# Ordering of in-place multiplies and of the split first reload in a hand-synchronised triple-buffered GEGLU kernel

A Trainium2 kernel in Tile, reviewed for correctness before it was run.

## The reference

~~~python
import numpy as np
from scipy.special import erf
def setup_inputs():
    batch, seq, dim = (32, 512, 2048)
    return {'x': np.random.randn(batch, seq, dim).astype(np.float32)}
def reference(x: np.ndarray) -> np.ndarray:
    half_dim = x.shape[-1] // 2
    x1, x2 = (x[..., :half_dim].copy(), x[..., half_dim:].copy())
    gelu_x1 = 0.5 * x1 * (1 + erf(x1 / np.sqrt(2)))
    return (gelu_x1 * x2).astype(np.float32)
import numpy as _np_drawn
_drawn = setup_inputs
def setup_inputs():
    _np_drawn.random.seed(182683824)
    return _drawn()
~~~

## The kernel before

This version failed with a data race:

~~~text
RaceCondition: Single-core race (core 0)
WRITE(x0_tile) without proper synchronization with prior op READ(x0_tile) which is DVE instruction #1, but this WRITE is only synchronized with DVE instructions through #0.
Prior Instruction I-90 : DVE TensorTensor wait:S[gelu_done]>=1 out=[dt.float32@x0_tile_set:[[16384, 128], [1, 2048]]] in=[dt.float32@x0_tile_set:[[16384, 128], [2048, 2], [1, 1024]], dt.float32@x0_tile_set+1024:[[16384, 128], [2048, 2], [1, 1024]]] op=AluOpType.mult  update:S[mul_done]++1
Current Instruction I-93 : DVE TensorTensor wait:S[gelu_done]>=2 out=[dt.float32@x0_tile_set+2048:[[16384, 128], [1, 2048]]] in=[dt.float32@x0_tile_set+4096:[[16384, 128], [2048, 2], [1, 1024]], dt.float32@x0_tile_set+5120:[[16384, 128], [2048, 2], [1, 1024]]] op=AluOpType.mult  update:S[mul_done]++1
~~~

~~~python
from contextlib import ExitStack
import concourse.bass as bass
import concourse.tile as tile
from concourse import bass_utils, mybir
from concourse._compat import with_exitstack
GELU = mybir.ActivationFunctionType.Gelu
@with_exitstack
def kernel_body(
    ctx: ExitStack,
    tc: tile.TileContext,
    x: bass.AP,
    out: bass.AP,
):
    nc = tc.nc
    P = nc.NUM_PARTITIONS
    x_flat = x.flatten_outer_dims()
    out_flat = out.flatten_outer_dims()
    n_rows, dim = x_flat.shape
    half = dim // 2
    R = 8
    x_t = x_flat.rearrange("(n p r) d -> n p r d", p=P, r=R)
    o_t = out_flat.rearrange("(n p r) d -> n p r d", p=P, r=R)
    n_tiles = x_t.shape[0]
    B = 3
    x_bufs = [nc.alloc_sbuf_tensor(f"x{k}_tile", [P, R, dim], x.dtype) for k in range(B)]
    o_bufs = [
        x_bufs[k][:, : R // 2, :].rearrange("p r (h d) -> p (r h) d", h=2) for k in range(B)
    ]
    first = [nc.alloc_semaphore(f"first{j}") for j in range(2)]
    ready = [nc.alloc_semaphore(f"ready{k}") for k in range(B)]
    late = nc.alloc_semaphore("late")
    gelu_done = nc.alloc_semaphore("gelu_done")
    mul_done = nc.alloc_semaphore("mul_done")
    tail_stored = nc.alloc_semaphore("tail_stored")
    n = {sem.name: 0 for sem in [*first, *ready, late, gelu_done, mul_done, tail_stored]}
    def counted(ins, sem, by):
        ins.then_inc(sem, by)
        n[sem.name] += by
    def load(i, rows, sem):
        ins = nc.sync.dma_start(out=x_bufs[i % B][:, rows, :], in_=x_t[i][:, rows, :])
        counted(ins, sem, 16)
        return ins
    def store(queue, i, rows, sem):
        queue.wait_ge(mul_done, n[mul_done.name])
        counted(
            queue.dma_start(out=o_t[i][:, rows, :], in_=o_bufs[i % B][:, rows, :]), sem, 16
        )
    for ins in (
        load(0, slice(0, 4), first[0]),
        load(0, slice(4, 8), first[1]),
        load(1, slice(0, 8), ready[1]),
        load(2, slice(0, 8), ready[2]),
    ):
        tc.no_tile_sem_insts.add(ins.ins.name)
    tc.close()
    tc.compile()
    for i in range(n_tiles):
        k = i % B
        last = i == n_tiles - 1
        pieces = i == 0 or last
        steps = ((0, 2), (2, 4), (4, 8)) if pieces else ((0, 5), (5, 8))
        for lo, hi in steps:
            rows = slice(lo, hi)
            if i == 0 and lo % 4 == 0:
                nc.scalar.wait_ge(first[lo // 4], 16)
            elif lo == 0:
                nc.scalar.wait_ge(ready[k], n[ready[k].name])
            if i == B and lo == 5:
                nc.scalar.wait_ge(late, 16)
            counted(
                nc.scalar.activation(
                    out=x_bufs[k][:, rows, :half], in_=x_bufs[k][:, rows, :half], func=GELU
                ),
                gelu_done,
                1,
            )
            nc.vector.wait_ge(gelu_done, n[gelu_done.name])
            counted(
                nc.vector.tensor_mul(
                    out=o_bufs[k][:, rows, :],
                    in0=x_bufs[k][:, rows, :half],
                    in1=x_bufs[k][:, rows, half:],
                ),
                mul_done,
                1,
            )
            if pieces and hi % 4 == 0:
                if last:
                    store(nc.sync, i, slice(hi - 4, hi), tail_stored)
                else:
                    store(nc.scalar, i, slice(hi - 4, hi), ready[k])
        if not pieces:
            if i == n_tiles - 2:
                store(nc.sync, i, slice(0, R), tail_stored)
            else:
                store(nc.scalar, i, slice(0, R), ready[k])
        if i == 0:
            nc.sync.wait_ge(mul_done, n[mul_done.name])
            load(B, slice(4, R), late)
        if i + B < n_tiles:
            nc.sync.wait_ge(ready[k], n[ready[k].name])
            load(i + B, slice(0, 4 if i == 0 else R), ready[k])
    nc.scalar.drain()
    for sem in (*first, *ready, late):
        nc.scalar.sem_clear(sem)
    nc.vector.drain()
    nc.vector.sem_clear(gelu_done)
    nc.sync.sem_clear(mul_done)
    nc.sync.wait_ge(tail_stored, n[tail_stored.name]).then_inc(
        tail_stored, -n[tail_stored.name]
    )
_INS = ['x']
_OUTS = [((32, 512, 1024), 'float32')]
def kernel(**inputs):
    import numpy as _np
    import concourse.bacc as _bacc
    import concourse.tile as _tile
    from concourse import mybir as _mybir
    from concourse.bass_utils import run_bass_kernel_spmd as _run
    nc = _bacc.Bacc("TRN2", target_bir_lowering=False, num_devices=1)
    arrays, args = {}, []
    for name in _INS:
        a = _np.ascontiguousarray(inputs[name])
        if a.dtype.kind in "iu":
            a = a.astype(_np.int64)
        arrays[f"in_{name}_dram"] = a
        args.append(nc.dram_tensor(f"in_{name}_dram", a.shape, _mybir.dt.from_np(a.dtype), kind="ExternalInput").ap())
    for i, (shape, dtype) in enumerate(_OUTS):
        dt = _mybir.dt.from_np(_np.dtype(dtype))
        args.append(nc.dram_tensor(f"out_{i}_dram", shape, dt, kind="ExternalOutput").ap())
    with _tile.TileContext(nc) as tc:
        kernel_body(tc, *args)
    r = _run(nc, [arrays], core_ids=[0])
    got = tuple(r.results[0][f"out_{i}_dram"] for i in range(len(_OUTS)))
    return got[0]
~~~

## The change

The kernel computes gelu(x1) * x2 over 16 tiles of 1024 rows. It uses three 64 KiB-per-partition input buffers and packs each product into the first four rows of its own input buffer, so no separate output buffers are needed. The change makes each later multiply of a tile wait for the previous multiply to complete, because its output lands on rows that the previous one read. It also moves the wait for the separately loaded upper half of tile 3 ahead of that tile's first activation, whose five rows reach into that half.

~~~diff
--- before.py
+++ after.py
@@ -64,17 +64,19 @@
             if i == 0 and lo % 4 == 0:
                 nc.scalar.wait_ge(first[lo // 4], 16)
             elif lo == 0:
                 nc.scalar.wait_ge(ready[k], n[ready[k].name])
-            if i == B and lo == 5:
+            if i == B and lo == 0:
                 nc.scalar.wait_ge(late, 16)
             counted(
                 nc.scalar.activation(
                     out=x_bufs[k][:, rows, :half], in_=x_bufs[k][:, rows, :half], func=GELU
                 ),
                 gelu_done,
                 1,
             )
+            if lo:
+                nc.vector.wait_ge(mul_done, n[mul_done.name])
             nc.vector.wait_ge(gelu_done, n[gelu_done.name])
             counted(
                 nc.vector.tensor_mul(
                     out=o_bufs[k][:, rows, :],
~~~

## The check

The check is the build for the chip, then a run in the instruction-level simulator with its race detector on. The run must end, and the outputs must be finite and agree with the reference within bounds. The ways it can end:

A. it passes
B. a data race: two accesses to the same memory (SBUF, PSUM or DRAM) that nothing orders, a PSUM bank conflict among them
C. a semaphore race: a wait that different increments can meet, or an increment or clear that is not ordered with a wait and can change what the wait sees
D. deadlock or hang: instructions wait on each other for ever, whether the build finds the cycle, the simulator stops, or the run times out
E. NaN or inf turns up in an output or on the way
F. wrong values: finite, but they differ from the reference by more than the check allows
G. a read of memory that was never written or still holds another tile's data, or an access out of bounds
H. the build refuses the kernel: no space, an operand or instruction that the hardware rules do not allow, or a check of the builder such as low-precision accumulation
I. the chip stops the program with an error

## The review, before the run

**Reported race, multiply against multiply.** Output row j occupies elements 1024j to 1024j+1023 of a partition, and input row r starts at 2048r.
- In tile 0, step (2,4) writes elements 2048–4095, which step (0,2) read. Step (4,8) writes 4096–8191, which step (2,4) read.
- In middle tiles, step (5,8) writes 5120–8191, inside the 0–10239 that step (0,5) read.
- `nc.vector.wait_ge(mul_done, n[mul_done.name])` runs before the current multiply is counted, so it names exactly the previous one. The order is closed and cannot deadlock.
- With `lo == 0` the buffer differs from the previous tile's. The multiply three tiles back is ordered through store, reload, activation and `gelu_done`.

**Overlap inside one multiply.** Writes at 1024r+c never run ahead of reads at 2048r+c. By the Trainium skill's VectorE page, fp32 `tensor_tensor` stays in 1× mode, so one ascending stream is safe.

**Split reload of tile 3.**
- `load(B, slice(4, R), late)` follows a sync wait for `mul_done` 3. Rows 4–7 are not part of `o_bufs[0]`, so pending stores do not touch them.
- Rows 0–3 are reloaded after `ready[0]` reaches 32, when both stores have landed.
- Tile 3 waits for `ready[0]` 48 and now `late` 16 before rows 0–4. The old `lo == 5` wait came after the first activation, whose rows include row 4. This is closed.

**Activation and loads.** Each activation works in place on rows that no running multiply writes. The second halves that `in1` reads arrive under the load wait that precedes the activation, and reach the vector engine through `gelu_done`.

**Stores.** Tile 0 and tile 15 half-stores read 0–4095 while the last multiply writes 4096–8191, so they are disjoint. Each store waits on `mul_done`.

**Counts.** `ready[1]` goes 16 (load 1), 32 (store 1), 48 (load 4), and so on; each wait takes the full running count. `tail_stored` collects 16 + 32 = 48 and is awaited at 48.

**Clears that hold.**
- `mul_done` is cleared by sync after sync waited for the last multiply. The scalar waits and the new vector waits all precede that multiply.
- `gelu_done` is cleared by its only waiter.
- `first` and `late` were awaited by the scalar engine that clears them.
- `ready[0]` and `ready[2]` end with the loads of tiles 15 and 14, both awaited by scalar.

**Least trusted place: `ready[1]` at the tail.** With `B = 3`, tiles 13, 14 and 15 have no successor, yet only `i == n_tiles - 2` and `last` store on `tail_stored`.
- Tile 13 takes `store(nc.scalar, i, slice(0, R), ready[k])` with k = 1.
- `if i + B < n_tiles` is false for 13 (16 < 16), so sync never waits for that increment. No later line does either.
- Scalar then runs `nc.scalar.drain()` and `nc.scalar.sem_clear(sem)` on `ready[1]`.
- A drain on scalar waits for the engine, and the DMA completes separately; the Trainium skill's DMA page gives the completion semaphore as the only ordering.
- So the +16 of store 13 is unordered with the clear. It could land afterwards and leave the semaphore non-zero, and the program could end with that store unobserved.
- In simulated time the store probably lands first, since load 15 and two more tiles of activations follow, so values should be right. A detector that judges by ordering can still reject it.

**Space, numerics.** Three buffers take 192 KiB of about 208 KiB usable. Everything is fp32 with a direct Gelu. The previous version already built and simulated.

Chances: A 0.40, B 0.06, C 0.46, D 0.02, E 0.01, F 0.02, G 0.01, H 0.01, I 0.01.

Forecast: C

## The result

The version failed with a semaphore race.

~~~text
SemaphoreRace: Activation (I-293) clears semaphore 103:ready1 from 160 to 0 but is not ordered after these increments of it, which may then land after it:
  Activation (I-262) (incremented it to 160)
~~~

## The repair

A later version passed the same check. Against the failing version:

~~~diff
--- before.py
+++ after.py
@@ -103,6 +103,8 @@
             nc.sync.wait_ge(ready[k], n[ready[k].name])
             load(i + B, slice(0, 4 if i == 0 else R), ready[k])
     nc.scalar.drain()
+    for sem in ready:
+        nc.scalar.wait_ge(sem, n[sem.name])
     for sem in (*first, *ready, late):
         nc.scalar.sem_clear(sem)
     nc.vector.drain()
~~~

## Why

The fault sits at the tail, in lines the change did not touch. Every store that is not routed to `tail_stored` increments `ready[k]`, through `store(nc.scalar, i, slice(0, R), ready[k])` or its half-tile form. In the body of the loop that increment is awaited before the rows that the store reads are reloaded, by `nc.sync.wait_ge(ready[k], n[ready[k].name])`. That wait stands under `if i + B < n_tiles`.

There are 32 · 512 = 16384 rows and 1024 rows per tile, so `n_tiles` is 16. With `B = 3`, tiles 13, 14 and 15 get no such wait. The code sends tile 14 (`if i == n_tiles - 2`) and tile 15 (`if last`) to `tail_stored`, which sync awaits at the end. Tile 13 falls between the two rules. Its store still goes to `ready[1]`, and nothing waits for it.

The counts give the tool's figure. Buffer 1 holds tiles 1, 4, 7, 10 and 13: five loads and five stores, each adding 16, so 160 in all. The scalar engine's last wait on `ready[1]` is the load wait of tile 13, at 144. The increment from 144 to 160 is therefore tile 13's store, issued from the scalar queue. This matches "Activation (I-262) (incremented it to 160)".

Scalar then runs `nc.scalar.drain()` and `nc.scalar.sem_clear(sem)`. Issue order on one engine does not make the DMA complete before the clear, and the drain waits for the engine, not for the transfer. The detector therefore reports that the increment "may then land after" the clear. Its "from 160 to 0" says that in this run the value was already 160 when the clear came. The objection is to the missing order, not to an observed late arrival.

The repair adds `nc.scalar.wait_ge(sem, n[sem.name])` for each semaphore in `ready`, on the engine that clears them and before the clear. For `ready[1]` it waits for 160, which only the complete last store can bring about. This is a cure, since the clear now really follows the increment. The output store of tile 13 is also awaited, where before it was not.

For `ready[0]` and `ready[2]` the added waits are redundant by count. Their last increments are the loads of tiles 15 and 14, at 176 and 144, and scalar already waited for those values at the start of those tiles. A wait on `ready[1]` alone, or routing tile 13's store to `tail_stored`, should also do (both not run).

The multiply wait on `mul_done` and the earlier wait on `late` have nothing to do with this message. The passing version keeps both and differs from the failing one only in the two added lines, so the data race first reported is gone there.

The evidence leaves two things open. The earlier version contains the same unordered clear, but its run stopped on the data race; whether it would have been rejected for the clear was not run. Nor does any run show whether moving the `late` wait was needed by itself.

## On a chip

It could do harm on a chip if the store finished after the clear: `ready[1]` would be left above zero, and a later execution that found that value could pass its first wait on `ready[1]` before the load had landed. The Trainium skill's page on DMA supports this, stating that a DMA's engines add to its semaphore independently as their data lands and that the semaphore must be 0 at its first DMA use. How often the store would be that late, and whether anything resets the semaphore between executions, is not shown; in the simulated run the count was already complete.

## The review in hindsight

The review forecast C and named the exact increment. The deciding step was to list the tiles without a successor and check each store against a later wait: "With `B = 3`, tiles 13, 14 and 15 have no successor, yet only `i == n_tiles - 2` and `last` store on `tail_stored`." It then refused to accept `nc.scalar.drain()` as an order for the DMA. It also kept apart the likely timing and the missing order, saying the store probably lands first and that a detector judging by ordering could still reject it; the tool's "from 160 to 0" bears that out.

Two small points. The timing remark says load 15 follows store 13, but `load(i + B, ...)` for tile 15 is written in trip 12, before store 13 in code order; the code does not order that load after the store, though scalar's wait for the load, in trip 15, does come after it, so the timing guess was still reasonable. The review also gave `ready[1]` only up to 48 and did not carry the count to the end. Setting the final 160 against scalar's last wait at 144 would have confirmed in numbers the +16 that the review had already found unawaited; the doubt it left to A was about how the detector judges, which the count does not settle.

## What to carry to other kernels

For every clear of a semaphore that sync or scalar DMAs increment, count the total increments over all trips and find a wait for that total that is ordered before the clear. In a loop with B buffers, check the last B trips one by one, because the wait that guards reuse of a buffer disappears there. A drain on scalar does not stand in for the completion semaphore of a DMA that scalar issued. When one reported race is fixed, read the unchanged tail again, since a run that stops at its first fault says nothing about the rest.
